# Finer column parts for the last layer's final gate tile: matmul order, sigmoid, gated add and output store

A Trainium2 kernel in raw Bass, reviewed for correctness before it was run.

## The reference

~~~python
import jax, jax.numpy as jnp
from jax import lax
import numpy as np
D_MODEL = 1024
BATCH = 1
SEQ = 256
DEPTH = 4
CHUNK = 64
N_MIXERS = 3
HEAD_DIM = 64
N_HEADS = D_MODEL // HEAD_DIM
FOX_BLOCK = 128
B_LEFT_CHUNKS = 8
REL_CLIP = 128
C_KV_HEADS = N_HEADS // 8
C_GROUP = N_HEADS // C_KV_HEADS
C_WINDOW = 128
C_LEFT_CHUNKS = C_WINDOW // CHUNK - 1
ROPE_THETA = 10000.0
D_FF = 2816
CONV_WIDTH = 3
PLE_DIM = 256
EPS = 1e-6
FORGET_BIAS = 4.0
N_A = (DEPTH + 2) // 3
N_B = (DEPTH + 1) // 3
N_C = DEPTH // 3
kernel_name = "hybrid_streaming_fox_relpos_swa_convffn"
def rms_norm(x, g):
    xf = x.astype(jnp.float32)
    y = xf * lax.rsqrt(jnp.mean(xf * xf, axis=-1, keepdims=True) + EPS)
    return (y * g.astype(jnp.float32)).astype(x.dtype)
def rope(x):
    S = x.shape[1]
    half = HEAD_DIM // 2
    inv = ROPE_THETA ** (-jnp.arange(half, dtype=jnp.float32) / half)
    ang = jnp.arange(S, dtype=jnp.float32)[:, None] * inv[None, :]
    cos = jnp.cos(ang)[None, :, None, :]
    sin = jnp.sin(ang)[None, :, None, :]
    xf = x.astype(jnp.float32)
    x1, x2 = xf[..., :half], xf[..., half:]
    return jnp.concatenate([x1 * cos - x2 * sin, x2 * cos + x1 * sin], axis=-1).astype(x.dtype)
def chunk_band(x, n_prev):
    B, S, H, Dh = x.shape
    nc = S // CHUNK
    xp = jnp.pad(x, ((0, 0), (n_prev * CHUNK, 0), (0, 0), (0, 0)))
    xc = xp.reshape(B, nc + n_prev, CHUNK, H, Dh)
    band = jnp.stack([xc[:, w:w + nc] for w in range(n_prev + 1)], axis=2)
    return band.reshape(B, nc, (n_prev + 1) * CHUNK, H, Dh)
def band_valid(nc, n_prev):
    c_idx = jnp.arange(nc)[:, None]
    w = jnp.arange((n_prev + 1) * CHUNK)[None, :] // CHUNK
    return c_idx - n_prev + w >= 0
def fox_mixer(h, w_in, b_f, qn, kn):
    B, S, D = h.shape
    proj = h @ w_in
    q = rms_norm(proj[..., :D].reshape(B, S, N_HEADS, HEAD_DIM), qn)
    k = rms_norm(proj[..., D:2 * D].reshape(B, S, N_HEADS, HEAD_DIM), kn)
    v = proj[..., 2 * D:3 * D].reshape(B, S, N_HEADS, HEAD_DIM)
    log_f = jax.nn.log_sigmoid((proj[..., 3 * D:] + b_f).astype(jnp.float32))
    cum = jnp.cumsum(log_f, axis=1).transpose(0, 2, 1)
    scale = HEAD_DIM ** -0.5
    outs = []
    for start in range(0, S, FOX_BLOCK):
        end = start + FOX_BLOCK
        s = jnp.einsum('bqhd,bkhd->bhqk', q[:, start:end], k[:, :end]).astype(jnp.float32) * scale
        s = s + cum[:, :, start:end, None] - cum[:, :, None, :end]
        mask = (start + jnp.arange(FOX_BLOCK))[:, None] >= jnp.arange(end)[None, :]
        s = jnp.where(mask, s, -jnp.inf)
        pr = jax.nn.softmax(s, axis=-1).astype(v.dtype)
        outs.append(jnp.einsum('bhqk,bkhd->bqhd', pr, v[:, :end]))
    return jnp.concatenate(outs, axis=1).reshape(B, S, D)
def chunk_relpos_mixer(h, w_in, rel_bias, qn, kn):
    B, S, D = h.shape
    nc = S // CHUNK
    L = (B_LEFT_CHUNKS + 1) * CHUNK
    proj = h @ w_in
    q = rms_norm(proj[..., :D].reshape(B, S, N_HEADS, HEAD_DIM), qn)
    k = rms_norm(proj[..., D:2 * D].reshape(B, S, N_HEADS, HEAD_DIM), kn)
    v = proj[..., 2 * D:].reshape(B, S, N_HEADS, HEAD_DIM)
    qc = q.reshape(B, nc, CHUNK, N_HEADS, HEAD_DIM)
    kb = chunk_band(k, B_LEFT_CHUNKS)
    vb = chunk_band(v, B_LEFT_CHUNKS)
    s = jnp.einsum('bcqhd,bckhd->bchqk', qc, kb).astype(jnp.float32) * (HEAD_DIM ** -0.5)
    rel = B_LEFT_CHUNKS * CHUNK + jnp.arange(CHUNK)[:, None] - jnp.arange(L)[None, :]
    idx = jnp.clip(rel, -REL_CLIP, REL_CLIP) + REL_CLIP
    bias = rel_bias[idx].astype(jnp.float32).transpose(2, 0, 1)
    s = s + bias[None, None]
    valid = band_valid(nc, B_LEFT_CHUNKS)
    s = jnp.where(valid[None, :, None, None, :], s, -jnp.inf)
    pr = jax.nn.softmax(s, axis=-1).astype(vb.dtype)
    return jnp.einsum('bchqk,bckhd->bcqhd', pr, vb).reshape(B, S, D)
def swa_sink_mixer(h, w_in, sinks, qn, kn):
    B, S, D = h.shape
    nc = S // CHUNK
    kvd = C_KV_HEADS * HEAD_DIM
    proj = h @ w_in
    q = rope(rms_norm(proj[..., :D].reshape(B, S, N_HEADS, HEAD_DIM), qn))
    k = rope(rms_norm(proj[..., D:D + kvd].reshape(B, S, C_KV_HEADS, HEAD_DIM), kn))
    v = proj[..., D + kvd:].reshape(B, S, C_KV_HEADS, HEAD_DIM)
    qc = q.reshape(B, nc, CHUNK, C_KV_HEADS, C_GROUP, HEAD_DIM)
    kb = chunk_band(k, C_LEFT_CHUNKS)
    vb = chunk_band(v, C_LEFT_CHUNKS)
    s = jnp.einsum('bcqngd,bcknd->bcngqk', qc, kb).astype(jnp.float32) * (HEAD_DIM ** -0.5)
    valid = band_valid(nc, C_LEFT_CHUNKS)
    s = jnp.where(valid[None, :, None, None, None, :], s, -jnp.inf)
    sink = jnp.broadcast_to(
        sinks.astype(jnp.float32).reshape(C_KV_HEADS, C_GROUP)[None, None, :, :, None, None],
        s.shape[:-1] + (1,))
    pr = jax.nn.softmax(jnp.concatenate([s, sink], axis=-1), axis=-1)[..., :-1].astype(vb.dtype)
    return jnp.einsum('bcngqk,bcknd->bcqngd', pr, vb).reshape(B, S, D)
def conv_ffn(h, w_up, conv_w, conv_b, w_down):
    u = h @ w_up
    u = lax.conv_general_dilated(
        u, conv_w[:, None, :], window_strides=(1,), padding=[(CONV_WIDTH - 1, 0)],
        dimension_numbers=('NWC', 'WIO', 'NWC'), feature_group_count=2 * D_FF) + conv_b
    gate, up = u[..., :D_FF], u[..., D_FF:]
    return (jax.nn.silu(gate) * up) @ w_down
def setup_inputs(seed: int = 0) -> dict:
    key = jax.random.key(seed)
    ks = jax.random.split(key, 24)
    f32 = jnp.float32
    D = D_MODEL
    nrm = lambda k, shape, s: jax.random.normal(k, shape, f32) * s
    gain = lambda k, shape: 1.0 + 0.05 * jax.random.normal(k, shape, f32)
    c_cols = D + 2 * C_KV_HEADS * HEAD_DIM
    return {
        "x": nrm(ks[0], (BATCH, SEQ, D), 1.0),
        "p": nrm(ks[1], (DEPTH, BATCH, SEQ, PLE_DIM), 1.0),
        "attn_norm": gain(ks[2], (DEPTH, D)),
        "w_in_a": nrm(ks[3], (N_A, D, 3 * D + N_HEADS), D ** -0.5),
        "b_f": FORGET_BIAS + 0.5 * jax.random.normal(ks[4], (N_A, N_HEADS), f32),
        "qn_a": gain(ks[5], (N_A, HEAD_DIM)),
        "kn_a": gain(ks[6], (N_A, HEAD_DIM)),
        "w_in_b": nrm(ks[7], (N_B, D, 3 * D), D ** -0.5),
        "rel_bias": nrm(ks[8], (N_B, 2 * REL_CLIP + 1, N_HEADS), 0.5),
        "qn_b": gain(ks[9], (N_B, HEAD_DIM)),
        "kn_b": gain(ks[10], (N_B, HEAD_DIM)),
        "w_in_c": nrm(ks[11], (N_C, D, c_cols), D ** -0.5),
        "sinks": nrm(ks[12], (N_C, N_HEADS), 0.5),
        "qn_c": gain(ks[13], (N_C, HEAD_DIM)),
        "kn_c": gain(ks[14], (N_C, HEAD_DIM)),
        "w_o": nrm(ks[15], (DEPTH, D, D), D ** -0.5),
        "ffn_norm": gain(ks[16], (DEPTH, D)),
        "w_up": nrm(ks[17], (DEPTH, D, 2 * D_FF), D ** -0.5),
        "conv_w": nrm(ks[18], (DEPTH, CONV_WIDTH, 2 * D_FF), CONV_WIDTH ** -0.5),
        "conv_b": nrm(ks[19], (DEPTH, 2 * D_FF), 0.01),
        "w_down": nrm(ks[20], (DEPTH, D_FF, D), D_FF ** -0.5),
        "ple_norm": gain(ks[21], (DEPTH, D)),
        "w_ple_gate": nrm(ks[22], (DEPTH, D, D), D ** -0.5),
        "w_ple_proj": nrm(ks[23], (DEPTH, PLE_DIM, D), PLE_DIM ** -0.5),
    }
def reference(x, p, attn_norm, w_in_a, b_f, qn_a, kn_a, w_in_b, rel_bias, qn_b, kn_b,
              w_in_c, sinks, qn_c, kn_c, w_o, ffn_norm, w_up, conv_w, conv_b, w_down,
              ple_norm, w_ple_gate, w_ple_proj):
    for i in range(DEPTH):
        m, j = i % N_MIXERS, i // N_MIXERS
        h = rms_norm(x, attn_norm[i])
        if m == 0:
            o = fox_mixer(h, w_in_a[j], b_f[j], qn_a[j], kn_a[j])
        elif m == 1:
            o = chunk_relpos_mixer(h, w_in_b[j], rel_bias[j], qn_b[j], kn_b[j])
        else:
            o = swa_sink_mixer(h, w_in_c[j], sinks[j], qn_c[j], kn_c[j])
        x = x + o @ w_o[i]
        x = x + conv_ffn(rms_norm(x, ffn_norm[i]), w_up[i], conv_w[i], conv_b[i], w_down[i])
        gate = jax.nn.sigmoid(rms_norm(x, ple_norm[i]) @ w_ple_gate[i])
        x = x + gate * (p[i] @ w_ple_proj[i])
    return x
_drawn_inputs = setup_inputs
def setup_inputs(seed=0):
    import zlib
    import numpy as np
    out = dict(_drawn_inputs(seed))
    spreads = {}
    factors = {'qn_a': 3.612,
     'kn_a': 4.14,
     'qn_b': 8.0,
     'kn_b': 8.0,
     'sinks': 8.0,
     'qn_c': 8.0,
     'kn_c': 8.0,
     'conv_b': 4.768,
     'ple_norm': 3.917}
    for name, (base, spread) in spreads.items():
        noise = np.random.default_rng([zlib.crc32(name.encode()), seed]).standard_normal(out[name].shape)
        drawn = base * np.exp(spread * noise) if base else spread * noise
        out[name] = __import__('jax').numpy.asarray(drawn.astype(out[name].dtype))
    for name, factor in factors.items():
        out[name] = (out[name] * factor).astype(out[name].dtype)
    return out
~~~

## The kernel before

This version passed the check below.

Parts that the change does not touch are left out, as marked.

~~~python
from contextlib import ExitStack
import concourse.bass as bass
from concourse import mybir
import numpy as np
F32 = mybir.dt.float32
F32R = mybir.dt.float32r
ALU = mybir.AluOpType
ACT = mybir.ActivationFunctionType
AX = mybir.AxisListType
P = 128
D = 1024
SEQ = 256
DEPTH = 4
TT = SEQ // P
KC = D // P
HEADS = 16
HD = 64
D_FF = 2816
FC = D_FF // P
PLE = 256
EPS = 1e-6
CHUNK = 64
BIG = 1.0e30
FOX, REL, SWA = 0, 1, 2
MIXER = [i % 3 for i in range(DEPTH)]
UNIT = 2048
HALF = UNIT // 2
RING = 4
RAW = 4
IN_UNITS = {FOX: 12, REL: 12, SWA: 5}
ROW_UNITS = 4
DOWN_UNITS = FC // 2
DOWN_TAIL = 3
FIRST_IN, FIRST_O, FIRST_PLE, FIRST_UP, FIRST_DOWN, FIRST_GATE = [], [], [], [], [], []
_u = 0
for _m in MIXER:
# ... lines 37 to 40 left out
    FIRST_DOWN.append(FIRST_UP[-1] + FC)
    FIRST_GATE.append(FIRST_DOWN[-1] + DOWN_UNITS)
    _u = FIRST_GATE[-1] + ROW_UNITS
UNITS = _u
BLOCKS = {
# ... lines 46 to 49 left out
SEQUENCE = {m: [(0, 0), (1, 0), (0, 1), (1, 1)] + [(i, t) for i in range(2, len(b)) for t in range(TT)]
            for m, b in BLOCKS.items()}
FIRST_BLOCK = [sum(len(BLOCKS[m]) for m in MIXER[:i]) for i in range(DEPTH)]
ITEMS = {m: [s for s in SEQUENCE[m] if b[s[0]][0] != "v"] for m, b in BLOCKS.items()}
VS = {m: [s for s in SEQUENCE[m] if "v" in b[s[0]][0]] for m, b in BLOCKS.items()}
FIRST_ITEM = [sum(len(ITEMS[m]) for m in MIXER[:i]) for i in range(DEPTH)]
FIRST_V = [sum(len(VS[m]) for m in MIXER[:i]) for i in range(DEPTH)]
C_MASKF, C_MASKW, C_MASKB, C_SEL, C_COS, C_SIN, C_END = np.cumsum([0, SEQ, SEQ, 64, HEADS, 64, 128]).tolist()
S_GAIN, S_SINK, S_END = np.cumsum([0, DEPTH * 2 * HD, HEADS]).tolist()
CUM_LO = 32
PAIRS = HEADS // 2
EARLY_PIECES = {FOX: 8, REL: 8, SWA: 3}
ITEMS_AFTER_PIECE = {FOX: {1: (2,), 3: (3,), 6: (4,), 7: (5,)}, SWA: {0: (2,), 1: (3,)}}
ITEMS_AFTER_PIECE[REL] = ITEMS_AFTER_PIECE[FOX]
RSTD_ORDER = {FOX: range(8), REL: range(8), SWA: (0, 2, 1, 3, 4, 5)}
STEP_PIECES = {0: (8, 9), 1: (10, 11), 2: (12,), 3: (13,), 4: (14,), 5: (15,)}
STEP_ITEMS = {1: (6, 7)}
STEP_O = {6: ((0, 0),), 7: ((1, 0),), 8: ((0, 1),), 9: ((1, 1),)}
O_TAIL = ((2, 0), (2, 1), (3, 0), (3, 1))
BEFORE_STEP_V = {2: (1,)}
STEP_V = {1: (0,), 4: (2,), 5: (3,)}
STEP_SPLITS = {1: (16,), 2: (17, 18), 3: (19,), 4: (20,), 5: (21,), 6: (22,), 7: (23,)}
LAST_UNIT = [u for L in range(DEPTH) for u in (FIRST_PLE[L] - 1, FIRST_GATE[L] - 1, FIRST_GATE[L] + ROW_UNITS - 1)]
def last_block(m):
    return len(BLOCKS[m]) - 1
def item_heads(m, block):
    return 2 if BLOCKS[m][block][0] == "kv" else 8
def pieces(m):
    return [(i, g, t) for i in range(2, len(BLOCKS[m])) for g in range(BLOCKS[m][i][2]) for t in range(TT)]
class Chain:
    def __init__(self, engine, sem):
        self.engine, self.sem, self.n = engine, sem, 0
    def inc(self, ins):
        ins.then_inc(self.sem, 1)
        self.n += 1
    def wait(self):
        self.engine.wait_ge(self.sem, self.n)
def over_units(engine, first, count, body, peel=False):
    turns = count // RING
    def call(j, i):
        u = first + j
        half = lambda q: ((2 * u + q) % RAW, (2 * u + q) // RAW + 1 + (0 if i is None else i * (2 * RING // RAW)))
        body(u if i is None else i * RING + u, u % RING, half, j if i is None else i * RING + j)
    for j in range(RING if peel else 0):
        call(j, None)
    with engine.Fori(int(peel), turns) as i:
        for j in range(RING):
            call(j, i)
# ... lines 98 to 101 left out
def trunk(nc, weights, x_in, p_in, gains, gain0_in, smalls, gainT_in, bf_in, conv, wf_in, rel_in, ident_in, consts_in, out):
    with ExitStack() as ctx:
        sb = lambda name, shape, dt=F32, c=ctx: c.enter_context(nc.sbuf_tensor(name, shape, dt))
        sem = lambda name: ctx.enter_context(nc.semaphore(name))
        w_raw = sb("w_raw", [P, RAW, HALF])
        w_hi = sb("w_hi", [P, RING, UNIT], F32R)
        w_lo = sb("w_lo", [P, RING, UNIT], F32R)
        x = sb("x", [P, TT, D])
        tok = sb("tok", [P, TT, D])
        hT_both = sb("hT_both", [P, KC * 2 * SEQ + 128], F32R)
        hT_at = lambda at: hT_both[:, at:at + KC * 2 * SEQ].rearrange("p (c a s) -> p c a s", c=KC, a=2)
# ... lines 113 to 118 left out
        nsink = sb("nsink", [P, HEADS])
        gainT = sb("gainT", [P, DEPTH, 2])
        gain0 = sb("gain0", [P, KC])
        conv_sb = sb("conv_sb", [P, DEPTH, FC, 8])
        wf = sb("wf", [P, 2, KC, 3 * HEADS], F32R)
        wf_hi, wf_lo = wf[:, :, :, 0:HEADS], wf[:, :, :, 2 * HEADS:3 * HEADS]
        p_hi = sb("p_hi", [P, 2, SEQ], F32R)
        p_lo = sb("p_lo", [P, 2, SEQ], F32R)
        ssq = sb("ssq", [P, TT, 2])
        rstd = sb("rstd", [P, TT])
        hsum = sb("hsum", [P, 4, 8])
        hrstd = sb("hrstd", [P, 2, 8])
# ... lines 131 to 137 left out
        with ExitStack() as ffn:
# ... lines 139 to 143 left out
            both_c = sb("both_c", [P, 2, SEQ], F32, ffn)
            pp = sb("pp", [P, TT, D], F32, ffn)
        with ExitStack() as early:
            sb("unused", [P, 20 * SEQ], F32, early)
# ... lines 148 to 151 left out
        kT_lo = sb("kT_lo", [P, HEADS // 2, SEQ], F32R)
        v_hi = sb("v_hi", [P, TT, D], F32R)
        v_lo = sb("v_lo", [P, TT, D], F32R)
        pT_hi = sb("pT_hi", [P, 2, 2, 3 * P], F32R)
        pT_lo = sb("pT_lo", [P, 2, 2, 3 * P], F32R)
# ... lines 157 to 161 left out
        with ExitStack() as only_swa:
            rope_c = sb("rope_c", [P, 512], F32, only_swa)
            rope_s = sb("rope_s", [P, 2, 512], F32, only_swa)
            rtab = sb("rtab", [P, 2, 2, TT, HD], F32, only_swa)
        with ExitStack() as only_rel:
            rel = sb("rel", [P, 2, 2, SEQ], F32, only_rel)
            p_end = sb("p_end", [P, 2, SEQ], F32, only_rel)
            wf_raw = sb("wf_raw", [P, 2, KC, HEADS], F32, only_rel)
        def p_raw(L):
            return p_late[:] if MIXER[L] == SWA else p_end[:]
        tok_row = tok[:].rearrange("p t d -> p (t d)")
        SC = {FOX: 4, REL: 4, SWA: 6}
        sq = tok_row[:, 0:512]
# ... lines 175 to 179 left out
        psum = ctx.enter_context(nc.psum_tensor("bank", [P, 8, 512], F32))
        bank = [psum[:, i, :] for i in range(8)]
        acc, aux = bank[:4], bank[4:]
        maskF = consts[:, C_MASKF:C_MASKF + SEQ]
        maskW = consts[:, C_MASKW:C_MASKW + SEQ]
        maskB = consts[:, C_MASKB:C_MASKB + CHUNK]
        sel_raw = consts[:, C_SEL:C_SEL + HEADS]
        cos = consts[:, C_COS:C_COS + 64].rearrange("p (t s) -> p t s", t=TT)
        sin = consts[:, C_SIN:C_END].rearrange("p (t a s) -> p t a s", t=TT, a=2)
        hgain = small[:, S_GAIN:S_SINK].rearrange("p (l a d) -> p l a d", l=DEPTH, a=2)
        sink = small[:, S_SINK:S_END]
        qr = small[:, S_GAIN:S_GAIN + TT * HEADS].rearrange("p (t h) -> p t h", t=TT)
        def in_bank(i, t):
            return acc[2 * t + i] if i < 2 else acc[2 + t] if i == 3 else acc[t]
        def item_bank(m, i):
            if m == SWA and i >= 4:
                return acc[i - 4]
            return aux[i - 2] if 2 <= i < 4 else aux[2 + i % 2]
        def rstd_count(L, i):
# ... lines 199 to 203 left out
        def pt_bank(h):
            return acc[2 + h % 2]
        def up_banks(L, slot):
            b = 4 + 2 * ((slot - FIRST_UP[L]) % 2)
            return psum[:, b:b + 2, :]
        o_banks = [acc[0], acc[1], aux[0], aux[1]]
        ple_banks = [aux[2], aux[3], acc[2], acc[3]]
        def row_bank(n, t, b):
            return (o_banks if n % 3 == 1 else acc)[2 * t + b]
        raw_landed = [sem(f"raw_landed{i}") for i in range(RAW)]
        hi_ready = sem("hi_ready")
# ... lines 215 to 223 left out
        conv_landed = sem("conv_landed")
        p_landed = sem("p_landed")
        rel_landed = [sem("rel_landed0"), sem("rel_landed1")]
        stored = [sem("stored0"), sem("stored1")]
        sink_ready = sem("sink_ready")
        wf_hi_ready = sem("wf_hi_ready")
        wf_zero = sem("wf_zero")
        wf_ready = sem("wf_ready")
        zero_ready = sem("zero_ready")
        x_ready = sem("x_ready")
        ssq_ready = sem("ssq_ready")
        rstd_ready = sem("rstd_ready")
        tok_ready = sem("tok_ready")
        tr_done = sem("tr_done")
        hT_hi_ready = sem("hT_hi_ready")
        hT_ready = sem("hT_ready")
        half_done = sem("half_done")
        tile_done = sem("tile_done")
        in_done = sem("in_done")
        sq_ready = sem("sq_ready")
        hsum_ready = sem("hsum_ready")
        hrstd_ready = sem("hrstd_ready")
        raw_ready = sem("raw_ready")
        qn_scaled = sem("qn_scaled")
        rope_s_ready = sem("rope_s_ready")
        qn_ready = sem("qn_ready")
        qk_tr = sem("qk_tr")
        qkT_hi_ready = sem("qkT_hi_ready")
        qkT_ready = sem("qkT_ready")
        v_hi_ready = sem("v_hi_ready")
        v_ready = sem("v_ready")
        v_zero = sem("v_zero")
        bias_ready = sem("bias_ready")
        sel_ready = sem("sel_ready")
        f_done = sem("f_done")
        f_z = sem("f_z")
        f_ln = sem("f_ln")
# ... lines 261 to 285 left out
        prod_done = sem("prod_done")
        gT_hi_ready = sem("gT_hi_ready")
        gT_ready = sem("gT_ready")
        ps_hi = sem("ps_hi")
        ps_ready = sem("ps_ready")
        pp_first = sem("pp_first")
        pp_second = sem("pp_second")
        sg_ready = sem("sg_ready")
        dve_own = sem("dve_own")
        act_own = sem("act_own")
        pool_own = sem("pool_own")
        def wait_tile(engine, update, t, b):
            if b == 0:
                engine.wait_ge(half_done, 2 * update + t + 1)
            elif t == 0:
                engine.wait_ge(tile_done, update + 1)
            else:
                engine.wait_ge(unit_used, LAST_UNIT[update] + 1)
        def wait_block(engine, L, i, t):
            if t == 0:
                engine.wait_ge(in_done, FIRST_BLOCK[L] + i + 1)
            else:
                engine.wait_ge(unit_used, FIRST_IN[L] + sum(b[2] for b in BLOCKS[MIXER[L]][:i + 1]))
        def group(L, name):
            return {"o": range(FIRST_O[L], FIRST_O[L] + ROW_UNITS),
                    "down": range(FIRST_GATE[L] - DOWN_TAIL, FIRST_GATE[L]),
                    "gate": range(FIRST_GATE[L], FIRST_GATE[L] + ROW_UNITS)}[name]
        def item_cols(m, n):
            return item_heads(m, ITEMS[m][n][0]) * HD
        def item_place(m, n):
            kind, c, _ = BLOCKS[m][ITEMS[m][n][0]]
            return ((qT_hi, qT_lo) if kind == "q" else (kT_hi, kT_lo)) + (4 * c, 2 if kind == "kv" else 4)
        def item_gain(L, i):
            which = 0 if BLOCKS[MIXER[L]][ITEMS[MIXER[L]][i][0]][0] == "q" else 1
            return gainT[:, L, which:which + 1]
        block = ctx.enter_context(nc.Block())
        @block.sync
        def _(sp):
            for t in range(TT):
                for b in range(2):
                    c = slice(b * 512, (b + 1) * 512)
                    sp.dma_start(x[:, t, c], x_in[t * P:(t + 1) * P, c]).then_inc(x_landed[2 * t + b], 16)
                if t == 0:
                    sp.dma_start(ident[:], ident_in).then_inc(ident_landed, 16)
                    sp.dma_start(gain0[:], gain0_in).then_inc(gain0_landed, 16)
                for g in range(t * 2, t * 2 + 2):
                    sp.dma_start(w_raw[:, g, :], weights[g]).then_inc(raw_landed[g], 16)
            turns = 2 * UNITS // RAW
            with sp.Fori(1, turns) as i:
                for j in range(RAW):
                    sp.wait_ge(lo_ready, i * RAW + (j - RAW + 1))
                    sp.dma_start(w_raw[:, j, :], weights[i * RAW + j]).then_inc(raw_landed[j], 16)
            for g in range(turns * RAW, 2 * UNITS):
                sp.wait_ge(lo_ready, g - RAW + 1)
                sp.dma_start(w_raw[:, g % RAW, :], weights[g]).then_inc(raw_landed[g % RAW], 16)
            for t in range(TT):
                for b in range(2):
                    c = slice(b * 512, (b + 1) * 512)
                    sp.wait_ge(x_ready, 4 * (3 * DEPTH - 1) + 2 * t + b + 1)
                    sp.dma_start(out[t * P:(t + 1) * P, c], x[:, t, c]).then_inc(stored[t], 16)
            for t in range(TT):
                sp.wait_ge(stored[t], 32)
        @block.scalar
        def _(act):
            own = Chain(act, act_own)
            def split_hi(u, slot, half, first=False, halves=(0, 1)):
                for q in halves:
                    raw, loads = half(q)
                    act.wait_ge(raw_landed[raw], loads * 16)
                    if not first and q == halves[0]:
                        act.wait_ge(unit_used, u - (RING - 1))
                    nc.scalar.activation(w_hi[:, slot, q * HALF:(q + 1) * HALF], w_raw[:, raw, :], ACT.Copy).then_inc(hi_ready, 1)
            def split_next(u):
                if u + RING < UNITS:
                    split_hi(u + RING, u % RING, half_of(u + RING))
            def split_half(first, j):
                u = first + j // 2 + RING
                split_hi(u, u % RING, half_of(u), halves=(j % 2,))
            def later(half):
                return lambda q: (half(q)[0], half(q)[1] + 2 * RING // RAW)
            def split_looped(u, slot, half, k):
                split_hi(u + RING, slot, later(half))
            def square(n, t):
                for b in range(2):
                    c = slice(b * 512, (b + 1) * 512)
                    if n:
                        act.wait_ge(x_ready, 4 * (n - 1) + 2 * t + b + 1)
                    else:
                        act.wait_ge(x_landed[2 * t + b], 16)
                    ins = nc.scalar.activation(tok[:, t, c], x[:, t, c], ACT.Square, scale=D ** -0.5,
                                               accum_out=ssq[:, t, b:b + 1])
                ins.then_inc(ssq_ready, 1)
            def round_hT(n, t, parts=(0, 1)):
                for b in parts:
                    act.wait_ge(tr_done, 4 * n + 2 * t + b + 1)
                    if n == 0:
                        act.wait_ge(gain0_landed, 16)
                        for k in range(4 * b, 4 * b + 4):
                            ins = nc.scalar.activation(hT_hi[:, k, t * P:(t + 1) * P],
                                                       row_bank(0, t, b)[:, (k - 4 * b) * P:(k - 4 * b + 1) * P],
                                                       ACT.Copy, scale=gain0[:, k:k + 1])
                        ins.then_inc(hT_hi_ready, 1)
                        continue
                    nc.scalar.activation((hT_up if n % 3 == 1 else hT)[:, 4 * b:4 * b + 4, 0, t * P:(t + 1) * P],
                                         row_bank(n, t, b)[:, :].rearrange("p (c s) -> p c s", c=4),
                                         ACT.Copy).then_inc(hT_hi_ready, 1)
            def sigmoids(L, t):
                for b in range(2):
                    wait_tile(act, 3 * L + 2, t, b)
                    nc.scalar.activation(tok[:, t, b * 512:(b + 1) * 512], acc[2 * t + b][:, :],
                                         ACT.Sigmoid).then_inc(sg_ready, 1)
            def norm(n, units, before=None, between=None):
                units = list(units)
                if before:
                    before(0)
                    split_half(units[0], 0)
                    square(n, 0)
                    split_half(units[0], 1)
                    split_next(units[1])
                else:
                    square(n, 0)
                    for u in units[:-2]:
                        split_next(u)
                round_hT(n, 0)
                if before:
                    before(1)
                if units[:-2]:
                    split_next(units[-2])
# ... lines 414 to 422 left out
            for b in range(2):
                split_hi(0, 0, half_of(0), first=True, halves=(b,))
                round_hT(0, 0, parts=(b,))
            split_hi(1, 1, half_of(1), first=True)
            square(0, 1)
# ... lines 428 to 432 left out
            nc.scalar.activation(wf_hi, wf_raw[:], ACT.Copy).then_inc(wf_hi_ready, 1)
            for L in range(DEPTH):
                m = MIXER[L]
                item0, v0 = FIRST_ITEM[L], FIRST_V[L]
# ... lines 437 to 697 left out
                act.preload_act_table(ACT.Sigmoid)
                if L + 1 < DEPTH:
                    norm(3 * L + 3, group(L, "gate"), before=lambda t: sigmoids(L, t))
                else:
# ... lines 702 to 704 left out
        def _(dve):
            own = Chain(dve, dve_own)
            def split_lo(u, slot, half, halves=(0, 1)):
                for q in halves:
                    dve.wait_ge(hi_ready, u * 2 + (q + 1))
                    cols = slice(q * HALF, (q + 1) * HALF)
                    nc.vector.tensor_tensor(w_lo[:, slot, cols], w_raw[:, half(q)[0], :], w_hi[:, slot, cols].bitcast(F32),
                                            ALU.subtract).then_inc(lo_ready, 1)
            def split_next(u):
                if u + RING < UNITS:
                    split_lo(u + RING, u % RING, half_of(u + RING))
            def split_half(first, j):
                u = first + j // 2 + RING
                split_lo(u, u % RING, half_of(u), halves=(j % 2,))
            def split_looped(u, slot, half, k):
                split_lo(u + RING, slot, half)
            def add_tile(n, t):
                for b in range(2):
                    c = slice(b * 512, (b + 1) * 512)
                    wait_tile(dve, n - 1, t, b)
                    nc.vector.tensor_tensor(x[:, t, c], x[:, t, c], row_bank(n, t, b)[:, :], ALU.add).then_inc(x_ready, 1)
            def add_gated(L, t):
                for b in range(2):
                    c = slice(b * 512, (b + 1) * 512)
                    dve.wait_ge(sg_ready, 4 * L + 2 * t + b + 1)
                    if t == 0 and b == 0:
                        dve.wait_ge(pp_first, 2 * (L + 1))
                        dve.wait_ge(pp_second, 2 * (L + 1))
                    own.inc(nc.vector.tensor_tensor(tok[:, t, c], tok[:, t, c], pp[:, t, c], ALU.mult))
                    own.wait()
                    nc.vector.tensor_tensor(x[:, t, c], x[:, t, c], tok[:, t, c], ALU.add).then_inc(x_ready, 1)
            def normalise(n, t):
                dve.wait_ge(rstd_ready, 2 * n + t + 1)
                if n:
                    dve.wait_ge(gain_landed, 16 * n)
                for b in range(2):
                    c = slice(b * 512, (b + 1) * 512)
                    if n == 0:
                        nc.vector.tensor_scalar(tok[:, t, c], x[:, t, c], rstd[:, t:t + 1], None, ALU.mult).then_inc(tok_ready, 1)
                        continue
                    nc.vector.scalar_tensor_tensor(tok[:, t, c], x[:, t, c], rstd[:, t:t + 1], gain[:, c],
                                                   ALU.mult, ALU.mult).then_inc(tok_ready, 1)
            def rest_hT(n, t, parts=(0, 1)):
                for b in parts:
                    dve.wait_ge(hT_hi_ready, 4 * n + 2 * t + b + 1)
                    if n == 0:
                        for k in range(4 * b, 4 * b + 4):
                            part = (slice(None), k, slice(t * P, (t + 1) * P))
                            ins = nc.vector.scalar_tensor_tensor(hT_lo[part], row_bank(0, t, b)[:, (k - 4 * b) * P:(k - 4 * b + 1) * P],
                                                                 gain0[:, k:k + 1], hT_hi[part].bitcast(F32), ALU.mult, ALU.subtract)
                        ins.then_inc(hT_ready, 1)
                        continue
# ... lines 757 to 792 left out
            for b in range(2):
                split_lo(0, 0, half_of(0), halves=(b,))
                rest_hT(0, 0, parts=(b,))
            split_lo(1, 1, half_of(1))
            dve.wait_ge(x_landed[2], 16)
# ... lines 798 to 804 left out
            nc.vector.tensor_tensor(wf_lo, wf_raw[:], wf_hi.bitcast(F32), ALU.subtract).then_inc(wf_ready, 1)
            for L in range(DEPTH):
                m = MIXER[L]
                item0, v0 = FIRST_ITEM[L], FIRST_V[L]
                def sum_item(i):
                    n, cols = item0 + i, item_cols(m, i)
                    dve.wait_ge(sq_ready, n + 1)
                    if i >= 4:
                        dve.wait_ge(hrstd_ready, rstd_count(L, i - 4))
                    elif item0:
                        dve.wait_ge(hrstd_ready, item0)
                    nc.vector.reduce_sum(hsum[:, n % 4, 0:cols // HD],
# ... lines 817 to 953 left out
                def sink_sums(pair):
# ... lines 955 to 959 left out
                    nc.vector.scalar_tensor_tensor(nmax[:, :, hs], nmax[:, :, hs], -1.0,
                                                   nsink[:, hs].unsqueeze(1).to_broadcast([P, 2, 2]),
                                                   ALU.mult, ALU.min).then_inc(max_ready, 1)
                def invert_sums(h):
                    dve.wait_ge(p_ready, 2 * (HEADS * L + h + 1))
# ... lines 965 to 1150 left out
        def _(pool):
            own = Chain(pool, pool_own)
            def load_gain(n):
                pool.wait_ge(tok_ready, 4 * n)
                pool.dma_start(gain[:], bass.AP(gains.tensor, n * D, [[0, P], [1, D]])).then_inc(gain_landed, 16)
            def load_bias(pair):
                pool.dma_start(rel[:, pair % 2, :, :], rel_in[:, 2 * pair:2 * pair + 2, :]).then_inc(rel_landed[pair % 2], 16)
# ... lines 1158 to 1184 left out
            nc.gpsimd.memset(cum[:].bitcast(F32), 0.0).then_inc(cum_zero, 1)
            pool.dma_start(small[:], bass.AP(smalls.tensor, 0, [[0, P], [1, S_END]])).then_inc(small_landed, 16)
            pool.wait_ge(small_landed, 48)
            for L in range(DEPTH):
# ... lines 1189 to 1193 left out
            for L in range(DEPTH):
                m = MIXER[L]
                item0 = FIRST_ITEM[L]
                if L:
                    pool.wait_ge(unit_used, FIRST_GATE[L - 1])
                    pool.dma_start(p_raw(L), p_in[L]).then_inc(p_landed, 16)
                    if m == SWA:
# ... lines 1201 to 1223 left out
                def turn_item(i):
# ... lines 1225 to 1238 left out
                    nc.gpsimd.tensor_tensor(qn[:, n % 3, 0:copies * cols].rearrange("p (h c d) -> p h c d", c=copies, d=HD),
                                            part(rope_c[:, 0:cols]), part(rope_s[:, i % 2, 0:cols]), ALU.add).then_inc(qn_ready, 1)
                    pool.wait_ge(qn_ready, n + 1)
                def prepare_bias(pair):
# ... lines 1243 to 1257 left out
                else:
                    for i in range(len(ITEMS[m])):
                        if i == 1 and L == 0:
                            pool.dma_start(consts[:], consts_in).then_inc(consts_landed, 16)
                        if i == 4 and L == 0:
                            pool.dma_start(conv_sb[:], conv).then_inc(conv_landed, 16)
                        if i == 6 and m == REL:
                            prepare_bias(0)
                            prepare_bias(1)
                        item_rstd(i)
                        scale_item(i)
                def row_steps():
                    for s in range(PAIRS):
                        if m == REL and s + 2 < PAIRS:
                            pool.wait_ge(s_min, 2 * (HEADS * L + 2 * s + 2))
                            load_bias(s + 2)
                        if m == REL and s and s + 1 < PAIRS:
                            prepare_bias(s + 1)
                        normalise_p(2 * s)
# ... lines 1277 to 1313 left out
                over_units(pool, FIRST_UP[L], FC, up_unit)
                if L + 1 < DEPTH and MIXER[L + 1] == SWA:
                    pool.wait_ge(wf_ready, 1)
                    rope_tables(L + 1)
                norm_rstd(3 * L + 2)
                if L + 1 < DEPTH:
                    load_gain(3 * L + 3)
        @block.tensor
        def _(pe):
            def three(out_ap, l_hi, l_lo, r_hi, r_lo, start, stop):
                nc.tensor.matmul(out_ap, l_hi, r_hi, start=start, stop=False, skip_group_check=True)
                nc.tensor.matmul(out_ap, l_hi, r_lo, start=False, stop=False, skip_group_check=True)
                return nc.tensor.matmul(out_ap, l_lo, r_hi, start=False, stop=stop, skip_group_check=True)
            def transpose_tok(n, t):
                for b in range(2):
                    pe.wait_ge(tok_ready, 4 * n + 2 * t + b + 1)
                    for c in range(4):
                        k = 4 * b + c
                        last = nc.tensor.transpose(row_bank(n, t, b)[:, c * P:(c + 1) * P],
                                                   tok[:, t, k * P:(k + 1) * P], ident[:])
                    last.then_inc(tr_done, 1)
            def rows_unit(first, k, count, t, left_hi, left_lo, banks, chunks=(0, 1)):
                slot = (first + k) % RING
                ts = slice(t * P, (t + 1) * P)
                for j in chunks:
                    c = 2 * k + j
                    for l, ws in ((left_hi, (w_hi, w_lo)), (left_lo, (w_hi,))):
                        for w in ws:
                            for b in range(2):
                                col = j * D + b * 512
                                last = nc.tensor.matmul(
                                    banks[2 * t + b][:, :], l[:, c, ts], w[:, slot, col:col + 512],
                                    start=(c == 0 and l is left_hi and w is w_hi),
                                    stop=(c == 2 * count - 1 and l is left_lo), skip_group_check=True)
                return last
            def last_rows_unit(first, k, count, t, left_hi, left_lo, banks):
                slot = (first + k) % RING
                ts = slice(t * P, (t + 1) * P)
                for b in range(2):
                    for j in range(2):
                        c = 2 * k + j
                        for l, w in ((left_hi, w_hi), (left_hi, w_lo), (left_lo, w_hi)):
                            col = j * D + b * 512
                            last = nc.tensor.matmul(banks[2 * t + b][:, :], l[:, c, ts], w[:, slot, col:col + 512], start=False,
                                                    stop=(j == 1 and l is left_lo), skip_group_check=True)
                    if b == 0:
                        last.then_inc(half_done, 1)
                return last
            def wait_unit(u):
                pe.wait_ge(lo_ready, u * 2 + 2)
            def second_pass(first, ks, count, left_hi, left_lo, next_norm):
                for k in ks:
                    if k == ks[-1] and next_norm is not None:
                        transpose_tok(next_norm, 0)
                    rows = last_rows_unit if k == ks[-1] else rows_unit
                    rows(first, k, count, 1, left_hi, left_lo, acc).then_inc(unit_used, 1)
            pe.wait_ge(ident_landed, 16)
            transpose_tok(0, 0)
            for L in range(DEPTH):
                m = MIXER[L]
                item0 = FIRST_ITEM[L]
                n0 = 3 * L
                def in_unit(i, g, u, t):
                    kind, _, units = BLOCKS[m][i]
                    width = 256 if kind == "kv" else 512
                    chunks = KC // units
                    ts = slice(t * P, (t + 1) * P)
                    for c in range(chunks):
                        if t == 0 and c in (0, chunks // 2):
                            pe.wait_ge(lo_ready, 2 * u + (1 if c == 0 else 2))
                        k = chunks * g + c
                        if i < 2 and k in (0, KC // 2):
                            pe.wait_ge(hT_ready, 4 * n0 + 2 * t + (1 if k == 0 else 2))
                        col = slice(c * width, (c + 1) * width)
                        last = three(in_bank(i, t)[:, 0:width], hT_hi[:, k, ts], hT_lo[:, k, ts],
                                     w_hi[:, u % RING, col], w_lo[:, u % RING, col], k == 0, k == KC - 1)
                    return last
                def transpose_items(*items):
                    for i in items:
                        n = item0 + i
                        pe.wait_ge(qn_ready, n + 1)
                        if m == SWA and i >= 4:
                            pe.wait_ge(sq_ready, n + 1)
                        elif i >= 4:
                            pe.wait_ge(qkT_ready, item0 + (i - 3 if i < 6 else i - 1))
                        elif m == FOX and i == 3:
                            pe.wait_ge(f_z, L // 3 + 1)
                        elif n and i < 2:
                            pe.wait_ge(qkT_ready, item0)
                        for c in range(item_place(m, i)[3]):
                            last = nc.tensor.transpose(item_bank(m, i)[:, c * P:(c + 1) * P], qn[:, n % 3, c * P:(c + 1) * P], ident[:])
                        last.then_inc(qk_tr, 1)
                pair_units = [(i, g) for i in range(2) for g in range(BLOCKS[m][i][2])]
                for t in range(TT):
                    for j, (i, g) in enumerate(pair_units):
                        u = FIRST_IN[L] + j
                        if t == 0:
                            if j == (len(pair_units) - 1 if L else 2):
                                transpose_tok(n0, 1)
                        last = in_unit(i, g, u, t)
                        ends = g == BLOCKS[m][i][2] - 1
                        if t == 0 and ends:
                            last.then_inc(in_done, 1)
                        if t == 1:
                            last.then_inc(unit_used, 1)
                transpose_items(0)
                if m == FOX:
# ... lines 1421 to 1423 left out
                    for k in range(KC):
                        for part in (hT_hi, hT_lo):
                            last = nc.tensor.matmul(aux[1][0:3 * HEADS, 0:SEQ], wf[:, k3, k, :], part[:, k, :],
                                                    start=k == 0 and part is hT_hi, stop=k == KC - 1 and part is hT_lo,
                                                    skip_group_check=True)
                    last.then_inc(f_done, 1)
                transpose_items(1)
                todo = pieces(m)
                def piece(j):
                    i, g, t = todo[j]
                    u = FIRST_IN[L] + len(pair_units) + j // 2
                    if g == 0:
                        if m == SWA:
                            pe.wait_ge(sq_ready, item0 + t + 1)
                            pe.wait_ge(v_ready, FIRST_V[L] + 1)
                        elif i < 4:
                            pe.wait_ge(sq_ready, item0 + (0 if i == 2 else 2) + t + 1)
                        elif i == 4:
                            pe.wait_ge(sq_ready, item0 + 4 + t + 1)
                        else:
                            pe.wait_ge(v_ready, FIRST_V[L] + t + 1)
                    last = in_unit(i, g, u, t)
                    if t == 1:
                        last.then_inc(unit_used, 1)
                    elif g == BLOCKS[m][i][2] - 1:
                        last.then_inc(in_done, 1)
                for j in range(EARLY_PIECES[m]):
# ... lines 1451 to 1455 left out
                def score_pair(pair):
# ... lines 1457 to 1461 left out
                    if pair == 4:
                        pe.wait_ge(qkT_ready, item0 + len(ITEMS[m]))
                    kp = pair // 4 if m == SWA else pair
                    halves = [slice(0, HD), slice(HD, P)]
# ... lines 1466 to 1494 left out
                def values(pair):
# ... lines 1496 to 1498 left out
                    if pair < 2 and m != SWA:
                        pe.wait_ge(qkT_ready, item0 + len(ITEMS[m]) - 1 + pair)
                    else:
                        pe.wait_ge(o_ready, PAIRS * L + pair - 1)
# ... lines 1503 to 1640 left out
                for k in range(ROW_UNITS):
                    wait_unit(FIRST_GATE[L] + k)
                    if k == ROW_UNITS - 1:
                        transpose_tok(n0 + 2, 1)
# ... lines 1645 to 1681 left out
def kernel(**inputs):
# ... lines 1683 to 1696 left out
    arrays = {
# ... lines 1698 to 1703 left out
        "gainT_in": np.tile(np.stack(heads).transpose(2, 0, 1), (2, 1, 1)),
# ... lines 1705 to 1713 left out
    args = {k: nc.dram_tensor(k, val.shape, F32, kind="ExternalInput").ap() for k, val in arrays.items()}
    out = nc.dram_tensor("out", (SEQ, D), F32, kind="ExternalOutput").ap()
# ... lines 1716 to 1719 left out
~~~

## The change

The tail of the kernel is a serial chain: last gate matmuls, sigmoid, multiply by the PLE projection, add to the residual, store. The change cuts the second 512-column half of the last token tile in the last layer into two 256-column parts, described by `gate_parts`. The sigmoid, gated add and store of columns 512 to 767 can then start while TensorE still finishes columns 768 to 1023. A new semaphore `quarter_done` marks the middle part, and every other layer and tile keeps its two halves.

~~~diff
--- before.py
+++ after.py
@@ -71,8 +71,10 @@
 STEP_SPLITS = {1: (16,), 2: (17, 18), 3: (19,), 4: (20,), 5: (21,), 6: (22,), 7: (23,)}
 LAST_UNIT = [u for L in range(DEPTH) for u in (FIRST_PLE[L] - 1, FIRST_GATE[L] - 1, FIRST_GATE[L] + ROW_UNITS - 1)]
 def last_block(m):
     return len(BLOCKS[m]) - 1
+def gate_parts(L, t):
+    return ((0, 512), (512, 768), (768, D)) if (L, t) == (DEPTH - 1, TT - 1) else ((0, 512), (512, D))
 def item_heads(m, block):
     return 2 if BLOCKS[m][block][0] == "kv" else 8
 def pieces(m):
     return [(i, g, t) for i in range(2, len(BLOCKS[m])) for g in range(BLOCKS[m][i][2]) for t in range(TT)]
@@ -238,8 +240,9 @@
         hT_hi_ready = sem("hT_hi_ready")
         hT_ready = sem("hT_ready")
         half_done = sem("half_done")
         tile_done = sem("tile_done")
+        quarter_done = sem("quarter_done")
         in_done = sem("in_done")
         sq_ready = sem("sq_ready")
         hsum_ready = sem("hsum_ready")
         hrstd_ready = sem("hrstd_ready")
@@ -300,8 +303,13 @@
             elif t == 0:
                 engine.wait_ge(tile_done, update + 1)
             else:
                 engine.wait_ge(unit_used, LAST_UNIT[update] + 1)
+        def wait_part(engine, L, t, i):
+            if i in (0, len(gate_parts(L, t)) - 1):
+                wait_tile(engine, 3 * L + 2, t, min(i, 1))
+            else:
+                engine.wait_ge(quarter_done, 1)
         def wait_block(engine, L, i, t):
             if t == 0:
                 engine.wait_ge(in_done, FIRST_BLOCK[L] + i + 1)
             else:
@@ -338,14 +346,14 @@
             for g in range(turns * RAW, 2 * UNITS):
                 sp.wait_ge(lo_ready, g - RAW + 1)
                 sp.dma_start(w_raw[:, g % RAW, :], weights[g]).then_inc(raw_landed[g % RAW], 16)
             for t in range(TT):
-                for b in range(2):
-                    c = slice(b * 512, (b + 1) * 512)
+                for b, part in enumerate(gate_parts(DEPTH - 1, t)):
+                    c = slice(*part)
                     sp.wait_ge(x_ready, 4 * (3 * DEPTH - 1) + 2 * t + b + 1)
                     sp.dma_start(out[t * P:(t + 1) * P, c], x[:, t, c]).then_inc(stored[t], 16)
             for t in range(TT):
-                sp.wait_ge(stored[t], 32)
+                sp.wait_ge(stored[t], 16 * len(gate_parts(DEPTH - 1, t)))
         @block.scalar
         def _(act):
             own = Chain(act, act_own)
             def split_hi(u, slot, half, first=False, halves=(0, 1)):
@@ -389,11 +397,11 @@
                     nc.scalar.activation((hT_up if n % 3 == 1 else hT)[:, 4 * b:4 * b + 4, 0, t * P:(t + 1) * P],
                                          row_bank(n, t, b)[:, :].rearrange("p (c s) -> p c s", c=4),
                                          ACT.Copy).then_inc(hT_hi_ready, 1)
             def sigmoids(L, t):
-                for b in range(2):
-                    wait_tile(act, 3 * L + 2, t, b)
-                    nc.scalar.activation(tok[:, t, b * 512:(b + 1) * 512], acc[2 * t + b][:, :],
+                for i, (a, z) in enumerate(gate_parts(L, t)):
+                    wait_part(act, L, t, i)
+                    nc.scalar.activation(tok[:, t, a:z], acc[2 * t + a // 512][:, a % 512:a % 512 + z - a],
                                          ACT.Sigmoid).then_inc(sg_ready, 1)
             def norm(n, units, before=None, between=None):
                 units = list(units)
                 if before:
@@ -723,10 +731,10 @@
                     c = slice(b * 512, (b + 1) * 512)
                     wait_tile(dve, n - 1, t, b)
                     nc.vector.tensor_tensor(x[:, t, c], x[:, t, c], row_bank(n, t, b)[:, :], ALU.add).then_inc(x_ready, 1)
             def add_gated(L, t):
-                for b in range(2):
-                    c = slice(b * 512, (b + 1) * 512)
+                for b, part in enumerate(gate_parts(L, t)):
+                    c = slice(*part)
                     dve.wait_ge(sg_ready, 4 * L + 2 * t + b + 1)
                     if t == 0 and b == 0:
                         dve.wait_ge(pp_first, 2 * (L + 1))
                         dve.wait_ge(pp_second, 2 * (L + 1))
@@ -1348,17 +1356,21 @@
                 return last
             def last_rows_unit(first, k, count, t, left_hi, left_lo, banks):
                 slot = (first + k) % RING
                 ts = slice(t * P, (t + 1) * P)
-                for b in range(2):
+                final = first == FIRST_GATE[-1] and t == TT - 1
+                parts = gate_parts(DEPTH - 1, t) if final else gate_parts(0, 0)
+                for i, (a, z) in enumerate(parts):
                     for j in range(2):
                         c = 2 * k + j
                         for l, w in ((left_hi, w_hi), (left_hi, w_lo), (left_lo, w_hi)):
-                            col = j * D + b * 512
-                            last = nc.tensor.matmul(banks[2 * t + b][:, :], l[:, c, ts], w[:, slot, col:col + 512], start=False,
+                            last = nc.tensor.matmul(banks[2 * t + a // 512][:, a % 512:a % 512 + z - a], l[:, c, ts],
+                                                    w[:, slot, j * D + a:j * D + z], start=False,
                                                     stop=(j == 1 and l is left_lo), skip_group_check=True)
-                    if b == 0:
+                    if i == 0:
                         last.then_inc(half_done, 1)
+                    elif i < len(parts) - 1:
+                        last.then_inc(quarter_done, 1)
                 return last
             def wait_unit(u):
                 pe.wait_ge(lo_ready, u * 2 + 2)
             def second_pass(first, ks, count, left_hi, left_lo, next_norm):
~~~

## The check

The check is the build for the chip, then a run in the instruction-level simulator with its race detector on. The run must end, and the outputs must be finite and agree with the reference within bounds. The ways it can end:

A. it passes
B. a data race: two accesses to the same memory (SBUF, PSUM or DRAM) that nothing orders, a PSUM bank conflict among them
C. a semaphore race: a wait that different increments can meet, or an increment or clear that is not ordered with a wait and can change what the wait sees
D. deadlock or hang: instructions wait on each other for ever, whether the build finds the cycle, the simulator stops, or the run times out
E. NaN or inf turns up in an output or on the way
F. wrong values: finite, but they differ from the reference by more than the check allows
G. a read of memory that was never written or still holds another tile's data, or an access out of bounds
H. the build refuses the kernel: no space, an operand or instruction that the hardware rules do not allow, or a check of the builder such as low-precision accumulation
I. the chip stops the program with an error

## The review, before the run

**PSUM bank of the split half (highest risk).** Before the change, each part that `last_rows_unit` finished was a whole bank. Part b=0 was `banks[2 * t]`, part b=1 was `banks[2 * t + 1]`, and `half_done` released the first bank only after PE had moved on to the second.

With t = 1 the new parts map as follows:
- (0, 512) is `acc[2][:, 0:512]`.
- (512, 768) is `acc[3][:, 0:256]`.
- (768, 1024) is `acc[3][:, 256:512]`.

The last two share one 2 KiB bank on all 128 partitions. PE raises `quarter_done` on the sixth matmul of the middle part. It then issues six more matmuls (j = 0, 1 times three hi/lo products) into `acc[3][:, 256:512]`.

ACT passes `engine.wait_ge(quarter_done, 1)` and reads `acc[3][:, 0:256]` in the sigmoid. Nothing orders that read against PE's remaining six writes. PE waits on nothing from ACT, and ACT waits for `unit_used` only before its third part.

The columns are disjoint, so the values would be right by address. However, the Trainium skill's page "PSUM — Partial Sum Buffer" says two engines on the same bank and 32-partition quadrant collide even at disjoint columns, and that guarding must be by bank, not by address. The overlap is also real in time: the activation is released exactly when those six 256-column matmuls start. The visible older code keeps to whole banks. `round_hT` waits for all four transposes of a bank, and `rest_hT` waits for ACT to finish with it.

**First part.** ACT reads `acc[2]` after `half_done` ≥ 2·11+1+1 = 24 while PE writes `acc[3]`. The banks differ, so this is safe.

**half_done, quarter_done, unit_used.** `half_done` still gets one increment per call, at i == 0. `quarter_done` gets one increment, because only the three-part list has an i with 0 < i < len−1, and it is awaited once at 1. The last part goes through `min(i, 1)` to `unit_used` ≥ `LAST_UNIT[11] + 1`. `final` needs `first == FIRST_GATE[-1]` and t == 1. The visible `rows(first, k, ...)` call passes `first` through, and the o and down passes have other bases. No hang is visible.

**sg_ready.** Before (L, t) = (3, 1) the count is 14. ACT adds three, and DVE waits for 15, 16 and 17 from `4 * L + 2 * t + b + 1`. The counts match, and no later layer uses the shifted numbers.

**x_ready.** The base is 44, tile 0 reaches 46, and tile 1 adds three. SP waits for 47, 48 and 49.

**stored.** Tile 0 waits for 32 and tile 1 for 48, which are the full totals of two and three DMAs. No intermediate value is used.

**SBUF parts.** The `tok`, `pp` and `x` slices use the same (a, z) on ACT, DVE and SP. They are disjoint and cover 0 to 1023. The in-engine chain `own.inc` / `own.wait` still separates the multiply from the add.

**Indices and accumulation.** The weight slice `j * D + a : j * D + z` has width z − a, equal to the output slice. All these matmuls use `start=False`, so no written-bits are cleared. Each column still receives all six products, with the same two chunks and three hi/lo terms, so numerics do not change.

**Other layers and tiles.** `gate_parts(0, 0)` gives the old two halves, with the same order of matmuls and the same increments.

**Build limits.** One more semaphore and 256-column moving operands break no size rule.

**Least trust.** The ACT sigmoid on `acc[3][:, 0:256]` against the PE matmuls on `acc[3][:, 256:512]`. The version passes only if the detector compares bytes and not banks.

A 26%, B 66%, C 2%, D 2%, E 0.5%, F 1%, G 0.5%, H 1%, I 1%.

Forecast: B.

## The result

The version failed with a data race.

~~~text
PsumBankConflict: PSUM bank conflict (core 0): Activation READ(bank) and the earlier PE WRITE(bank) both use PSUM bank 3, partitions 0-31, and nothing orders them: the earlier instruction is PE instruction #6970 and engine Activation is only synchronized with PE instructions through #6964. Two engines may not access one 2048-byte PSUM bank within the same 32-partition quadrant at the same time, reads included and whether or not their bytes overlap (here partitions 0-127 on PE and 0-127 on Activation): the bank is one single-ported RAM per partition and the hardware does not arbitrate. On trn2 the NEFF runs to completion and NRT reports TRAINIUM_NC_ERROR_TYPE_PSUM_COLLISION (NRT_EXEC_COMPLETED_WITH_ERR, code 1004), a colliding read can return corrupted data and a colliding Activation or DVE write is mostly dropped; measured for every pairing of a PE write, an Activation read or write and a DVE read or write in one block, clean across quadrants and across banks. Order the two with a semaphore wait, or put them on different banks. (neuron-cc's scheduler fences such pairs, in a pass concourse does not run; Tile serializes the accesses to each PSUM bank.)
Prior Instruction I-13689 :  PE Matmult out=[dt.float32@bank_set+1792:[[4096, 128], [1, 256]]] in=[dt.float32r@w_hi_set+1792:[[8192, 128], [1, 256]], dt.float32r@hT_both_set+3968:[[4224, 128], [1, 128]]] start_tensor_calc=False stop_tensor_calc=True tile_size=(128, 128) tile_position=(0, 0)  update:S[unit_used]++1
Current Instruction I-3278 : ACT Activation wait:S[quarter_done]>=1 out=[dt.float32@tok_set+1536:[[2048, 128], [1, 256]]] in=[dt.float32@bank_set+1536:[[4096, 128], [1, 256]], 0, 1, 0] func=ActivationFunctionType.Sigmoid  update:S[sg_ready]++1
~~~

## The repair

A later version passed the same check. Against the failing version:

~~~diff
--- before.py
+++ after.py
@@ -298,18 +298,20 @@
         act_own = sem("act_own")
         pool_own = sem("pool_own")
         def wait_tile(engine, update, t, b):
             if b == 0:
                 engine.wait_ge(half_done, 2 * update + t + 1)
             elif t == 0:
                 engine.wait_ge(tile_done, update + 1)
             else:
                 engine.wait_ge(unit_used, LAST_UNIT[update] + 1)
+        def gate_bank(L, t, i):
+            return acc[2 * t + i] if i < 2 else aux[0]
         def wait_part(engine, L, t, i):
             if i in (0, len(gate_parts(L, t)) - 1):
                 wait_tile(engine, 3 * L + 2, t, min(i, 1))
             else:
                 engine.wait_ge(quarter_done, 1)
         def wait_block(engine, L, i, t):
             if t == 0:
                 engine.wait_ge(in_done, FIRST_BLOCK[L] + i + 1)
             else:
@@ -394,19 +396,19 @@
                                                        ACT.Copy, scale=gain0[:, k:k + 1])
                         ins.then_inc(hT_hi_ready, 1)
                         continue
                     nc.scalar.activation((hT_up if n % 3 == 1 else hT)[:, 4 * b:4 * b + 4, 0, t * P:(t + 1) * P],
                                          row_bank(n, t, b)[:, :].rearrange("p (c s) -> p c s", c=4),
                                          ACT.Copy).then_inc(hT_hi_ready, 1)
             def sigmoids(L, t):
                 for i, (a, z) in enumerate(gate_parts(L, t)):
                     wait_part(act, L, t, i)
-                    nc.scalar.activation(tok[:, t, a:z], acc[2 * t + a // 512][:, a % 512:a % 512 + z - a],
+                    nc.scalar.activation(tok[:, t, a:z], gate_bank(L, t, i)[:, 0:z - a],
                                          ACT.Sigmoid).then_inc(sg_ready, 1)
             def norm(n, units, before=None, between=None):
                 units = list(units)
                 if before:
                     before(0)
                     split_half(units[0], 0)
                     square(n, 0)
                     split_half(units[0], 1)
                     split_next(units[1])
@@ -1351,38 +1353,53 @@
                                 col = j * D + b * 512
                                 last = nc.tensor.matmul(
                                     banks[2 * t + b][:, :], l[:, c, ts], w[:, slot, col:col + 512],
                                     start=(c == 0 and l is left_hi and w is w_hi),
                                     stop=(c == 2 * count - 1 and l is left_lo), skip_group_check=True)
                 return last
             def last_rows_unit(first, k, count, t, left_hi, left_lo, banks):
                 slot = (first + k) % RING
                 ts = slice(t * P, (t + 1) * P)
-                final = first == FIRST_GATE[-1] and t == TT - 1
-                parts = gate_parts(DEPTH - 1, t) if final else gate_parts(0, 0)
-                for i, (a, z) in enumerate(parts):
+                for b in range(2):
                     for j in range(2):
                         c = 2 * k + j
                         for l, w in ((left_hi, w_hi), (left_hi, w_lo), (left_lo, w_hi)):
-                            last = nc.tensor.matmul(banks[2 * t + a // 512][:, a % 512:a % 512 + z - a], l[:, c, ts],
-                                                    w[:, slot, j * D + a:j * D + z], start=False,
+                            col = j * D + b * 512
+                            last = nc.tensor.matmul(banks[2 * t + b][:, :], l[:, c, ts], w[:, slot, col:col + 512], start=False,
                                                     stop=(j == 1 and l is left_lo), skip_group_check=True)
-                    if i == 0:
+                    if b == 0:
                         last.then_inc(half_done, 1)
-                    elif i < len(parts) - 1:
-                        last.then_inc(quarter_done, 1)
+                return last
+            def final_unit(k):
+                slot = (FIRST_GATE[-1] + k) % RING
+                ts = slice((TT - 1) * P, TT * P)
+                parts = gate_parts(DEPTH - 1, TT - 1)
+                for group in [(j,) for j in range(2)] if k < ROW_UNITS - 1 else [(0, 1)]:
+                    for i, (a, z) in enumerate(parts):
+                        for j in group:
+                            c = 2 * k + j
+                            for l, w in ((hT_hi, w_hi), (hT_hi, w_lo), (hT_lo, w_hi)):
+                                last = nc.tensor.matmul(gate_bank(DEPTH - 1, TT - 1, i)[:, 0:z - a], l[:, c, ts],
+                                                        w[:, slot, j * D + a:j * D + z],
+                                                        start=(c == 0 and l is hT_hi and w is w_hi),
+                                                        stop=(c == KC - 1 and l is hT_lo), skip_group_check=True)
+                        if k == ROW_UNITS - 1 and i < len(parts) - 1:
+                            last.then_inc(half_done if i == 0 else quarter_done, 1)
                 return last
             def wait_unit(u):
                 pe.wait_ge(lo_ready, u * 2 + 2)
             def second_pass(first, ks, count, left_hi, left_lo, next_norm):
                 for k in ks:
                     if k == ks[-1] and next_norm is not None:
                         transpose_tok(next_norm, 0)
+                    if first == FIRST_GATE[-1]:
+                        final_unit(k).then_inc(unit_used, 1)
+                        continue
                     rows = last_rows_unit if k == ks[-1] else rows_unit
                     rows(first, k, count, 1, left_hi, left_lo, acc).then_inc(unit_used, 1)
             pe.wait_ge(ident_landed, 16)
             transpose_tok(0, 0)
             for L in range(DEPTH):
                 m = MIXER[L]
                 item0 = FIRST_ITEM[L]
                 n0 = 3 * L
                 def in_unit(i, g, u, t):
~~~

## Which parts matter

Each of these was run through the same check:

- only the part of the repair at lines 307 to 307 (from `def wait_part(engine, L, t, i):`) of the failing version: failed with a data race, as before
- the repair without its part at lines 403 to 403 (from `nc.scalar.activation(tok[:, t, a:z], acc[2 * t + a // 512][:, a % 512:`) of the failing version: gave wrong values ("output 0 (1, 256, 1024): relative error 7.235e-02 (under 2e-2 is asked for); farthest at (0, 235, 948): 2.7668662071228027 for -1.5185167789459229")
- the repair without its part at lines 1380 to 1380 (from `rows = last_rows_unit if k == ks[-1] else rows_unit`) of the failing version: deadlocked ("DeadlockException: Deadlock detected! / simulate(): machine quiescent with 11 timeline(s) still parked — deadlock: /   core 0 I-118: parked on SemWait { wait: SyncWait { sync_type: semaphore, id: 128, ant_name: Some("x_ready"), wait_mode: sem_ge_imm, wait_value: Some(48), wait_reg: None }, receive_overhead_ns: 0 }")

## Why

**The fault.** The change makes two parts of the last gate tile share one PSUM bank and lets ACT read the first while PE still writes the second. For L = 3, t = 1, `gate_parts` returns `((0, 512), (512, 768), (768, D))`. Both `last_rows_unit` and `sigmoids` address bank `2 * t + a // 512` at column `a % 512`. The middle part is therefore `acc[3][:, 0:256]` and the last part `acc[3][:, 256:512]`.

**Order of events.** Each part takes six matmuls: two chunks j times three hi/lo products. The sixth matmul of the middle part carries `last.then_inc(quarter_done, 1)`. PE then issues the last part's six without waiting for ACT. ACT passes `engine.wait_ge(quarter_done, 1)` and starts its Sigmoid on the middle part. Within this `sigmoids` call ACT waits for `unit_used` only before its third part.

**The message agrees.**
- The read is at `bank_set+1536` = 3·512 + 0, 256 columns, behind `wait:S[quarter_done]>=1`.
- The write is at `bank_set+1792` = 3·512 + 256, with `update:S[unit_used]++1`, so it is the last matmul of the call.
- ACT is synchronized "through #6964" and the write is #6970. The six from #6965 to #6970 match the last part's six matmuls.

The bytes are disjoint. The checker objects to the bank and quadrant, not to an overlap.

**What cures it.** The repair gives the last part its own bank: `return acc[2 * t + i] if i < 2 else aux[0]`. ACT reads `acc[3]` after `quarter_done` while PE writes bank 4. The sigmoid of the last part reads bank 4 after its wait on `unit_used`. The overlap in time remains but no bank is shared, so this is a cure and not a silenced check.

Three pieces work together, and the partial runs bear on each:
- **The definition of `gate_bank`** (inserted before line 307). Alone it changes nothing, because nothing calls it: the same data race.
- **The sigmoid's operand** (line 403). Without it, ACT still reads columns 768 to 1023 from `acc[3][:, 256:512]`, which PE no longer fills in this pass. The run gave wrong values, farthest at (0, 235, 948): token tile 1, inside that column range.
- **The call of `final_unit`** (line 1380). Without it, the repaired `last_rows_unit` runs, and it no longer raises `quarter_done`. In code order, ACT's middle sigmoid waits for `quarter_done`. DVE's middle `add_gated` then waits for `sg_ready` 16, and SP's middle store for `x_ready` 44 + 2 + 1 + 1 = 48, the value in the printed deadlock line. No engine holds the others in a cycle; the only increment sits in `final_unit`, which is never called.

`final_unit` covers all gate units of this pass, not just the last. A separate bank needs its own accumulation from chunk 0, hence `start=(c == 0 and l is hT_hi and w is w_hi)` and `stop=(c == KC - 1 and l is hT_lo)`.

**What has nothing to do with it.** The `sg_ready`, `x_ready` and `stored` counts and the sliced stores stay as they were and pass. The wait on `quarter_done` also stays, and its increment moves into `final_unit`. Putting `last_rows_unit` back to two halves looks like tidying, since the final pass no longer reaches it; keeping the failing form beside the rest of the repair was not run.

**Not settled.** What the stale columns in the wrong-value run held is not shown. That `aux[0]` is free in this pass rests on the passing run, as some lines that use it are left out. Making ACT's middle part wait for `unit_used` should also remove the race, at the cost of the overlap gained there; not run.

## On a chip

Yes, whenever the read and the writes overlap in time, which the early release invites. The Trainium skill's page "PSUM — Partial Sum Buffer" reports, measured on trn2, that a TensorE write and a ScalarE read in one bank and quadrant collide even on disjoint columns. The run ends with status 1004, and the reader mostly gets wrong data, which here would enter the gate and the output.

## The review in hindsight

The review forecast B and named the exact pair: the sigmoid on `acc[3][:, 0:256]` against the PE matmuls on `acc[3][:, 256:512]`. The deciding step was turning `a // 512` and `a % 512` into bank numbers for the three parts, and then counting six matmuls after `quarter_done` with no wait between the engines. The tool's #6964 and #6970 are that same count.

It also set aside the correct argument that the columns are disjoint, by going to the bank rule instead of the byte ranges. Its semaphore sums (24 for `half_done`, 15 to 17 for `sg_ready`, 47 to 49 for `x_ready`, 48 for `stored`) fit the repair, which leaves those counts alone and passes. No real flaw shows in the reasoning. The 26% left for a pass rested on doubt whether the detector compares banks or bytes, although the check's list already counts a PSUM bank conflict under B.

## What to carry to other kernels

When a change splits work on a PSUM tile so that a reader can start earlier, compute the bank of every piece, not only its columns. Two engines in one 2 KiB bank and 32-partition quadrant need an ordering wait or separate banks, even where no byte overlaps. A piece moved to its own bank needs its whole accumulation moved there, here with its own start, and its reader moved with it. In the runs above, leaving the reader on the old bank gave wrong values, and leaving out the new producer call removed the only increment and hung the run.
